# A change to a kernel

A Trainium2 kernel in Tile. Each change is traced through the code before it is run; then its result is given, and at the end why.

## The inputs

From the reference program:

~~~python
D_MODEL = 1024
BATCH = 1
SEQ = 512
DEPTH = 2
N_EVEN = (DEPTH + 1) // 2
N_ODD = DEPTH // 2
EPS = 1e-6
NEG_INF = -1e30
Q_BLOCK = 128
FOX_WIDTH = D_MODEL // 2
FOX_HEAD_DIM = 64
FOX_HEADS = FOX_WIDTH // FOX_HEAD_DIM
SC_WIDTH = D_MODEL - FOX_WIDTH
SC_GROUPS = SC_WIDTH // 64
SC_K = 3
AB_IN = 3 * FOX_WIDTH + FOX_HEADS + 3 * SC_WIDTH
LRU_WIDTH = D_MODEL
LRU_BW = 256
LRU_BLOCKS = LRU_WIDTH // LRU_BW
RG_CONV_K = 4
RG_C = 8.0
RG_MIN_RAD = 0.9
RG_MAX_RAD = 0.999
MEM_LEN = 256
MEM_HEADS = 4
MEM_HEAD_DIM = D_MODEL // MEM_HEADS
D_FF = ((8 * D_MODEL // 3 + 255) // 256) * 256
D_MIX = D_MODEL
POOL_WIDTH = D_MIX // 4
POOL_WINDOWS = (2, 4, 8, 16)
POOL_GROUP_DIM = POOL_WIDTH // len(POOL_WINDOWS)
NSA_WIDTH = D_MIX - POOL_WIDTH
N_Q_HEADS = 8
HEAD_DIM = NSA_WIDTH // N_Q_HEADS
N_KV_GROUPS = 2
HEADS_PER_GROUP = N_Q_HEADS // N_KV_GROUPS
KV_WIDTH = N_KV_GROUPS * HEAD_DIM
N_BRANCHES = 3
CMP_STRIDE = 16
CMP_BLOCK = 2 * CMP_STRIDE
SLC_BLOCK = 64
WINDOW = 512
def setup_inputs(seed=0):
    out = dict(first_inputs(seed))
    for name, value in second_inputs(seed + 1).items():
        if name != "x":
            out[name + "_2"] = value
    return out
def setup_inputs(seed=0):
    import zlib
    import numpy as np
    out = dict(_drawn_inputs(seed))
    spreads = {}
    factors = {'g_mix_post': 2.668,
     'g_cross_pre': 3.039,
     'g_cross_post': 2.722,
     'g_ffn_pre': 2.776,
     'g_ffn_post': 3.911,
     'c_conv_b': 3.164,
     'c_b_a': 39.359,
     'c_b_i': 8.0,
     'pool_scale_2': 22.623,
     'cmp_pos_k_2': 90.331,
     'cmp_k_w1_2': 2.841,
     'cmp_k_w2_2': 2.874,
     'cmp_pos_v_2': 33.072,
     'ln1_b_2': 3.445,
     'b_gate_2': 2.855}
    for name, (base, spread) in spreads.items():
        noise = np.random.default_rng([zlib.crc32(name.encode()), seed]).standard_normal(out[name].shape)
        drawn = base * np.exp(spread * noise) if base else spread * noise
        out[name] = jnp.asarray(drawn.astype(out[name].dtype))
    for name, factor in factors.items():
        out[name] = (out[name] * factor).astype(out[name].dtype)
    return out
~~~

## The kernel

This version passes the check below. Parts that the changes do not touch are left out, as marked.

~~~python
from contextlib import ExitStack
import numpy as np
import concourse.bass as bass
import concourse.tile as tile
from concourse import mybir
from concourse._compat import with_exitstack
F32 = mybir.dt.float32
F32R = mybir.dt.float32r
AF = mybir.ActivationFunctionType
OP = mybir.AluOpType
AX = mybir.AxisListType
P = 128
T = 512
NT = T // P
D = 1024
ND = D // P
DEPTH = 2
MEM = 256
NEG = -1e30
RMS_EPS = 1e-6
LN_EPS = 1e-5
ALPHA = (2.0 * DEPTH) ** 0.25
DFF = 2816
PARTS = ((0, 8), (8, 7), (15, 7))
FOXW = 512
HD2 = 96
GELU_C = 0.044715
GELU_S = 0.7978845608028654
UNIT = 512
AHEAD = 4
LOADS = 2
WBUFS = AHEAD + 4
def _cols(v):
    v = np.asarray(v).reshape(-1)
    return v.reshape(v.size // P, P).T
def _taps(w):
    w = np.asarray(w)
    return w.reshape(w.shape[0], -1, P).transpose(2, 0, 1).reshape(P, -1)
def _rep_heads(v):
    o = np.zeros((P, 1), np.float32)
    for j in range(4):
        o[32 * j:32 * j + 8, 0] = v
    return o
def _rows(a):
    o = np.zeros((P, a.shape[1]), np.float32)
    o[:a.shape[0]] = a
    return o
def _params():
    ent = []
    for l in range(DEPTH):
        for n in ("g_mix_pre", "g_mix_post", "g_cross_pre", "g_mem", "g_cross_post", "g_ffn_pre", "g_ffn_post"):
            ent.append(((n, l), ND, lambda i, n=n, l=l: _cols(i[n][l])))
    ent.append((("b_f",), 1, lambda i: _rep_heads(i["ab_b_f"][0])))
    ent.append((("ab_conv",), 12, lambda i: _taps(i["ab_conv_w"][0])))
    ent.append((("c_conv",), 32, lambda i: _taps(i["c_conv_w"][0])))
    for n in ("c_conv_b", "c_b_a", "c_b_i", "c_lam"):
        ent.append(((n,), ND, lambda i, n=n: _cols(i[n][0])))
    for l in range(DEPTH):
        for n in ("ln1_g_2", "ln1_b_2", "ln2_g_2", "ln2_b_2", "ln3_g_2", "ln3_b_2"):
            ent.append(((n, l), ND, lambda i, n=n, l=l: _cols(i[n][l])))
        ent.append((("b_gate", l), 24, lambda i, l=l: np.broadcast_to(i["b_gate_2"][l], (P, 24))))
        ent.append((("pool_scale", l), 2, lambda i, l=l: _cols(i["pool_scale_2"][l])))
        for n in ("cmp_pos_k_2", "cmp_pos_v_2"):
            ent.append(((n, l), 32, lambda i, n=n, l=l: _rows(i[n][l].T)))
        for n in ("cmp_k_w2_2", "cmp_v_w2_2"):
            ent.append(((n, l), HD2, lambda i, n=n, l=l: _rows(i[n][l])))
    q = np.arange(P)
    ent.append((("ident",), P, lambda i: np.eye(P, dtype=np.float32)))
    ent.append((("causal",), P, lambda i: np.where(q[:, None] >= q[None, :], 0.0, NEG).astype(np.float32)))
    ent.append((("hm8",), 8, lambda i: (q[:, None] % 32 == np.arange(8)[None, :]).astype(np.float32)))
    ent.append((("hm4",), 4, lambda i: np.where(q[:, None] // 32 == np.arange(4)[None, :], 0.5, 0.0).astype(np.float32)))
    win = np.where(q < 64, [[2], [8]], [[4], [16]]).astype(np.float32)
    ent.append((("invw",), 2, lambda i: (1.0 / win).T.astype(np.float32)))
    ent.append((("rc16",), 32, lambda i: (1.0 / np.minimum(np.arange(1, 17)[None, None, :], win.T[:, :, None])).reshape(P, 32).astype(np.float32)))
    t = np.arange(4)[None, :, None] * P + q[:, None, None]
    n = np.arange(32)[None, None, :]
    ok = ((16 * n + 31 <= t) & (n < 31)).reshape(P, P)
    ent.append((("cadd",), P, lambda i: np.where(ok, 0.0, NEG).astype(np.float32)))
    ent.append((("cmul",), P, lambda i: ok.astype(np.float32)))
    at, o = {}, 0
    for key, n, _ in ent:
        at[key] = (o, n)
        o += n
    return ent, at, o
def _kt(name, idx, rows, c0, cn):
    return tuple((name, idx, r, rn, c0, cn, 0, P * j) for j, (r, rn) in enumerate(rows))
def _full(k0, n, base=0, step=P):
    return [(base + (k0 + j) * step, step) for j in range(n)]
def _width(key):
    w = max(b[7] + b[5] for b in key)
    return w + (-w) % P if w < UNIT else w
def _pack(order, inp):
    out = np.zeros((len(order), P, UNIT), np.float32)
    for u, key in enumerate(order):
        for name, idx, r, rn, c, cn, to_r, to_c in key:
            out[u, to_r:to_r + rn, to_c:to_c + cn] = inp[name][idx][r:r + rn, c:c + cn]
    return out
class _Weights:
    def __init__(self, nc, pool, src, order, record):
        self.nc, self.pool, self.src, self.order, self.record = nc, pool, src, order, record
        self.loaded, self.split, self.used = 0, 0, 0
        self.stage, self.parts = {}, {}
        self.behind = lambda: None
    def _ahead(self, loads, splits):
        nc, pool = self.nc, self.pool
        n = len(self.order)
        while self.split < min(splits, n) or self.loaded < min(loads, n):
            if self.loaded < min(loads, n) and self.loaded - self.split <= LOADS:
                i = self.loaded
                w = _width(self.order[i])
                s = pool.tile([P, UNIT], F32, tag="ws", bufs=LOADS + 1, name=f"ws{i}")
# ... lines 112 to 118 left out
            h = pool.tile([P, UNIT], F32R, tag="wh", bufs=WBUFS, name=f"wh{i}")
            l = pool.tile([P, UNIT], F32R, tag="wl", bufs=WBUFS, name=f"wl{i}")
# ... lines 121 to 124 left out
    def start(self):
        if not self.record:
            self._ahead(LOADS + 1, 0)
    def take(self, key):
        i = self.used
        if self.record:
            self.order.append(key)
            self._ahead(i + 1, i + 1)
        else:
            assert self.order[i] == key, (i, key, self.order[i])
            self._ahead(i + 1 + AHEAD + LOADS, i + 1 + AHEAD)
        self.used += 1
        self.behind()
        return self.parts.pop(i)
def _run_all(gen):
    try:
        while True:
            next(gen)
    except StopIteration as e:
        return e.value
def _weave(main, fill, rate):
    due = 0.0
    for _ in main:
        due += rate
        while due >= 1.0:
            due -= 1.0
            next(fill, None)
    for _ in fill:
        pass
class _Sum(list):
    summed = False
class _Stages:
    def __init__(self):
        self.live = []
    def tick(self):
        self.live = [g for g in self.live if next(g, self) is not self]
    def add(self, gen):
        if next(gen, self) is not self:
            self.live.append(gen)
    def flush(self):
        while self.live:
            self.tick()
class _Core:
    def __init__(self, ctx, tc, w, pv, xT, memT, out, order, record):
        nc = self.nc = tc.nc
        self.tc = tc
        self.out_ap = out
        _, at, npv = _params()
        const = ctx.enter_context(tc.tile_pool(name="const", bufs=1))
        main = ctx.enter_context(tc.tile_pool(name="main", bufs=1))
        wpool = ctx.enter_context(tc.tile_pool(name="weights", bufs=1))
        self.tmp = ctx.enter_context(tc.tile_pool(name="tmp", bufs=1))
        self.psum = ctx.enter_context(tc.tile_pool(name="psum", bufs=1, space=bass.MemoryType.PSUM))
        ctx.enter_context(tc.manual_schedule())
        self.x = main.tile([P, ND, T], F32, name="x")
        self.hh = main.tile([P, ND, T], F32R, name="hh")
        self.hl = main.tile([P, ND, T], F32R, name="hl")
        self.y = main.tile([P, ND, T], F32, name="y")
        pvt = const.tile([P, npv], F32, name="pvt")
        self.pv = lambda *key: pvt[:, at[key][0]:at[key][0] + at[key][1]]
        self.memT = memT
        xv = xT.rearrange("(c p) t -> p c t", p=P)
        self.W = _Weights(nc, wpool, w, order, record)
        self.bg = _Stages()
        self.W.behind = self.bg.tick
        nc.sync.dma_start(self.x[:, 0], xv[:, 0])
        nc.sync.dma_start(pvt, pv)
        for c in range(1, ND):
            nc.sync.dma_start(self.x[:, c], xv[:, c])
        self.W.start()
        self.ones = const.tile([P, P], F32, name="ones")
        nc.vector.memset(self.ones, 1.0)
        self.avg = const.tile([P, P], F32, name="avg")
        nc.vector.memset(self.avg, 1.0 / P)
        self.half = const.tile([P, 4], F32, name="half")
        nc.vector.memset(self.half, -0.5)
        self.ident = self.pv("ident")
        self.identr = const.tile([P, P], F32R, name="identr")
        nc.vector.tensor_copy(self.identr, self.ident)
        self.causal = const.tile([P, P], F32R, name="causal")
        nc.vector.tensor_copy(self.causal, self.pv("causal"))
    def dump(self):
        for k in range(ND):
            self.nc.sync.dma_start(self.out_ap[k * P:(k + 1) * P, :], self.x[:, k])
    def t(self, tag="t", bufs=5, w=T, dt=F32):
        return self.tmp.tile([P, w], dt, tag=tag, bufs=bufs, name=tag)
    def s(self, w=8):
        return self.tmp.tile([P, 8], F32, tag="s", bufs=24, name="s")[:, :w]
    def ps(self, tag="ps"):
        return self.psum.tile([P, T], F32, tag=tag, bufs=6 if tag == "ps" else 2, name=tag)
    def lo(self, out, src, hi):
        self.nc.vector.tensor_tensor(out, src, hi.bitcast(F32), op=OP.subtract)
    def hi(self, out, src, scale=1.0):
        self.nc.scalar.activation(out, src, AF.Copy, scale=scale)
    def split(self, h, l, src):
        self.hi(h, src)
        self.lo(l, src, h)
    def mm3(self, ps, a, b, start, stop):
        (ah, al), (bh, bl) = a, b
        mm = self.nc.tensor.matmul
        mm(ps, ah, bh, start=start, stop=False)
        mm(ps, ah, bl, start=False, stop=False)
        mm(ps, al, bh, start=False, stop=stop)
    def h(self, k, rows=P, c0=0, c1=T):
        return self.hh[:rows, k, c0:c1], self.hl[:rows, k, c0:c1]
    def lin(self, keys, rhs, rows, M=P, N=T):
        ps = self.ps()
        k, K = 0, len(rows)
        for key in keys:
            wh, wl = self.W.take(key)
            for j in range(_width(key) // P):
                r = rows[k]
                c = slice(P * j, P * j + M)
                self.mm3(ps[:M, :N], (wh[:r, c], wl[:r, c]), rhs(k), k == 0, k == K - 1)
                k += 1
            yield
        return ps
    def lin_group(self, keysets, rhs, rows):
        pss = [self.ps() for _ in keysets]
        k, K = 0, len(rows)
        for keys in zip(*keysets):
            ws = [self.W.take(key) for key in keys]
            for j in range(_width(keys[0]) // P):
                r = rows[k]
                c = slice(P * j, P * j + P)
                for ps, (wh, wl) in zip(pss, ws):
                    self.mm3(ps, (wh[:r, c], wl[:r, c]), rhs(k), k == 0, k == K - 1)
                k += 1
        return pss
    def lin_keys(self, name, idx, c0, cn=P):
        return [_kt(name, idx, _full(k0, 4), c0, cn) for k0 in (0, 4)]
    def diag(self, col, n):
        d = self.t("diag", 1)
        for j in range(n):
            self.nc.vector.tensor_scalar(d[:, j * P:(j + 1) * P], self.ident, col[:, j:j + 1], None, op0=OP.mult)
        return d
    def bcast(self, col, n, tag):
        ps = self.ps(tag)
        self.nc.tensor.matmul(ps[:, :n * P], self.ones, self.diag(col, n)[:, :n * P], start=True, stop=True)
        return ps
    def compact(self, ps, accs, n):
        for j in range(n):
            for i, a in enumerate(accs):
                self.nc.tensor.matmul(ps[:, j:j + 1], a[:, j * P:(j + 1) * P], self.ones[:, :1],
                                      start=i == 0, stop=i == len(accs) - 1)
    def rstd(self, accs, n=NT):
        c = self.ps()
        self.compact(c, accs, n)
        v, r = self.s(n), self.s(n)
        self.nc.vector.tensor_scalar(v, c[:, :n], 1.0 / D, RMS_EPS, op0=OP.mult, op1=OP.add)
        self.nc.gpsimd.tensor_tensor(r, v, self.half[:, :n], op=OP.pow)
        return r
    def keep(self, ps, w=T, tag="R", bufs=2):
        r = self.t(tag, bufs)
        self.nc.scalar.activation(r[:, :w], ps[:, :w], AF.Copy)
        return r
    def sumsq(self, src, state):
        sq = self.t("sq", 2)
        self.nc.scalar.activation(sq[:, :src.shape[-1]], src, AF.Square)
        state.append(sq)
    def fold(self, state):
        if len(state) == 2:
            acc = state[0] if getattr(state, "summed", False) else self.t("acc", 1)
            state.summed = True
            self.nc.vector.tensor_tensor(acc, state[0], state[1], op=OP.add)
            state[:] = [acc]
    def prenorm_chunk(self, c, g, state):
        x = self.x[:, c]
        self.hi(self.hh[:, c], x, g[:, c:c + 1])
        self.nc.vector.scalar_tensor_tensor(self.hl[:, c], x, g[:, c:c + 1], self.hh[:, c].bitcast(F32),
                                            op0=OP.mult, op1=OP.subtract)
        self.fold(state)
        self.sumsq(x, state)
    def prenorm(self, g):
        state = _Sum()
        for c in range(ND):
            self.prenorm_chunk(c, g, state)
        return state
    def add_y(self, c, gp, R):
        t = self.t()
        self.nc.vector.scalar_tensor_tensor(t, self.y[:, c], gp[:, c:c + 1], R, op0=OP.mult, op1=OP.mult)
        self.nc.vector.tensor_tensor(self.x[:, c], self.x[:, c], t, op=OP.add)
    def residual(self, state, gp, g, fill=iter(()), hooks={}):
        next(fill, None)
        r = self.rstd(state)
        next(fill, None)
        next(fill, None)
        R = self.bcast(r, NT, "Y")
        for _ in fill:
            pass
        nxt = _Sum()
        for c in range(ND):
            if c in hooks:
                hooks[c]()
            self.add_y(c, gp, R)
            if g is not None:
                self.prenorm_chunk(c, g, nxt)
            else:
# ... lines 323 to 325 left out
    def out(self, name, idx, rows, order, rhs=None):
        K = len(order)
        keys = lambda m: [_kt(name, idx, [rows[k] for k in order[k0:k0 + 4]], m * P, P) for k0 in range(0, K, 4)]
        src = rhs or self.h
        get = lambda k: src(order[k], rows[order[k]][1])
        rn = [rows[k][1] for k in order]
        pss = self.lin_group([keys(m) for m in range(4)], get, rn)
        for m in range(ND):
            yield m, pss[m] if m < 4 else _run_all(self.lin(keys(m), get, rn))
    def y_out(self, gen, hooks={}):
        state = _Sum()
        for m, ps in gen:
            if m in hooks:
                hooks[m]()
            self.fold(state)
            self.sumsq(ps, state)
            self.nc.vector.tensor_copy(self.y[:, m], ps)
        return state
    def ffn(self, l, gate, up, down, R, done):
        nc = self.nc
        R = R if R is None else R
        with self.tc.tile_pool(name="ffn", bufs=1) as pool:
            for p, (j0, n) in enumerate(PARTS):
                hh = pool.tile([P, 8, T], F32R, tag="hidh", name=f"hidh{p}")
                hl = pool.tile([P, 8, T], F32R, tag="hidl", name=f"hidl{p}")
# ... lines 351 to 354 left out
                if p == 0:
                    first = self.lin_group([kg(0), ku(0), kg(1), ku(1)], self.h, rows)
                    if R is not None:
                        R = R()
                for j in range(n):
# ... lines 360 to 365 left out
                    g = pg
                    if R is not None:
                        g = self.t()
                        nc.vector.tensor_tensor(g, pg, R, op=OP.mult)
                    nc.scalar.activation(th, g, AF.Tanh, scale=0.5)
                    nc.vector.scalar_tensor_tensor(a, th, 1.0, g, op0=OP.add, op1=OP.mult)
                    nc.vector.tensor_tensor(b, a, pu, op=OP.mult)
                    if R is not None:
                        nc.vector.tensor_tensor(b, b, R, op=OP.mult)
                    self.split(hh[:, j], hl[:, j], b)
# ... lines 376 to 384 left out
        def done(m, ps, p):
            y = self.y[:, m]
            if p == 0:
                nc.scalar.activation(y, ps, AF.Copy, scale=0.5)
                return
            nc.vector.scalar_tensor_tensor(y, ps, 0.5, y, op0=OP.mult, op1=OP.add)
            if p == len(PARTS) - 1:
                self.fold(nxt)
                self.sumsq(y, nxt)
        self.ffn(l, ("w_ffn_gu", 0), ("w_ffn_gu", DFF), "w_ffn_down", g, done)
        return nxt
    def ffn2(self, l, n, ln):
        def done(m, ps, p):
            x = self.x[:, m]
            self.nc.vector.scalar_tensor_tensor(x, ps, 0.25, x, op0=OP.mult, op1=OP.add)
            if p == len(PARTS) - 1:
                ln.add(m)
        self.ffn(l, (f"ffn{n}_w_gate_2", 0), (f"ffn{n}_w_up_2", 0), f"ffn{n}_w_down_2", None, done)
class _LayerNorm:
    def __init__(self, core, pool):
        self.c, self.pool = core, pool
        self.d, self.sq = [], _Sum()
    def add(self, m):
        if m == 0:
            return
        if m == 1:
            ps = self.c.ps("Y")
            self.c.nc.tensor.matmul(ps, self.c.avg, self.c.x[:, 0], start=True, stop=True)
            self.shift = self.c.keep(ps)
            self._chunk(0)
        self._chunk(m)
    def _chunk(self, m):
        c = self.c
        x = c.x[:, m]
        c.nc.vector.tensor_tensor(x, x, self.shift, op=OP.subtract)
        if len(self.d) == 2:
            acc = self.d[0] if m > 2 else self.pool.tile([P, T], F32, tag="accs", name="accs")
            c.nc.vector.tensor_tensor(acc, self.d[0], self.d[1], op=OP.add)
            self.d = [acc]
        c.fold(self.sq)
        self.d.append(x)
        c.sumsq(x, self.sq)
    def finish(self, g, b, last=None):
# ... lines 428 to 438 left out
        R = c.bcast(r, NT, "Y")
        C = c.bcast(cc, NT, "Y")
        for k in range(ND):
            t = c.t()
            x = c.x[:, k]
            nc.vector.tensor_tensor(t, x, R, op=OP.mult)
            nc.vector.tensor_tensor(t, t, C, op=OP.subtract)
            f = c.t()
            nc.gpsimd.tensor_scalar(f, t, g[:, k:k + 1], b[:, k:k + 1], op0=OP.mult, op1=OP.add)
            if last is not None:
                nc.sync.dma_start(last[k * P:(k + 1) * P, :], f)
                continue
            nc.scalar.activation(c.hh[:, k], t, AF.Identity, scale=g[:, k:k + 1], bias=b[:, k:k + 1])
            c.lo(c.hl[:, k], f, c.hh[:, k])
            nc.gpsimd.tensor_scalar(x, f, ALPHA, 1.0, op0=OP.mult, op1=OP.mult)
def _pipe(jobs, ready=lambda n: None):
    st = _Stages()
    for n, job in enumerate(jobs):
        ready(n)
        st.tick()
        st.add(job)
        yield
    while st.live:
        st.tick()
        yield
class _Attention:
    def __init__(self, core, pool, stride, chunks, probs=5):
        self.c, self.pool, self.stride, self.chunks, self.probs = core, pool, stride, chunks, probs
    def tile(self, scores, i, n, turned, gate=None, last=None):
        c, nc = self.c, self.c.nc
        S = scores()
        m, z, r = c.s(1), c.s(1), c.s(1)
        p = self.pool.tile([P, n], F32, tag=f"p{n}" if self.chunks == 2 else "p", bufs=self.probs, name="p")
        nc.vector.tensor_reduce(m, S[:, :n], axis=AX.X, op=OP.max, negate=True)
        nc.scalar.activation(p, S[:, :n], AF.Exp, bias=m, accum_out=z)
        yield
        nc.vector.reciprocal(r, z)
        if gate is not None:
            nc.vector.tensor_tensor(r, r, gate, op=OP.mult)
        nc.gpsimd.tensor_scalar(p, p, r, 1.0, op0=OP.mult, op1=OP.mult)
        yield
        yield
        if i == 0:
            w = self.stride * (self.chunks - 1) + T
            turned[:] = [self.pool.tile([P, w], F32R, tag=f"pt{x}", name=f"pt{x}") for x in "hl"]
        self.turn(p, i, n // P, turned)
        yield
        if last is not None:
            last()
    def turn(self, p, i, n, turned):
        c, nc = self.c, self.c.nc
        ps = c.ps()
        for k in range(n):
            nc.tensor.transpose(ps[:, k * P:(k + 1) * P], p[:, k * P:(k + 1) * P], c.ident)
        src = ps[:, :n * P].rearrange("p (k q) -> p k q", q=P)
        view = []
        for pt in turned:
            base = pt[:, i * P:i * P + P]
            view.append(bass.AP(tensor=base.tensor, offset=base.offset, ap=[base.ap[0], [self.stride, n], [1, P]]))
        nc.scalar.activation(view[0], src, AF.Copy)
        c.lo(view[1], src, view[0])
    def keys(self, turned, k, q0):
        o = self.stride * k
        return [pt[:, o + q0:o + T] for pt in turned]
def fox(c, state):
    nc = c.nc
    name = "ab_w_in"
    with c.tc.tile_pool(name="fox", bufs=1) as pool:
        vh = pool.tile([P, NT, FOXW], F32R, name="vh")
        vl = pool.tile([P, NT, FOXW], F32R, name="vl")
        kz = [[[pool.tile([P, T], F32R, name=f"kz{i}{a}{x}") for x in "hl"] for a in "ab"] for i in range(2)]
# ... lines 510 to 513 left out
        stat = pool.tile([P, T], F32R, name="stat")
        nmov = pool.tile([P, T], F32, name="nmov")
# ... lines 516 to 529 left out
        R = c.keep(c.bcast(r, NT, "Y"))
# ... lines 531 to 536 left out
        def forget():
            bf = c.pv("b_f")
            z, e, a, s2 = (pool.tile([P, T], F32, tag="p", bufs=4, name="p") for _ in range(4))
# ... lines 540 to 569 left out
        def project(p):
# ... lines 571 to 573 left out
            q[p] = [pool.tile([P, T], F32R, tag=f"q{x}", bufs=2, name=f"q{x}") for x in "hl"]
# ... lines 575 to 584 left out
        def short(m):
            o = 3 * FOXW + 8
            cu = pool.tile([P, T + 2], F32, tag="cu", bufs=2, name="cu")
# ... lines 588 to 603 left out
        def filling():
            for p in range(1, 4):
                yield from project(p)
                yield from short(p)
# ... lines 608 to 610 left out
        c.bg.flush()
        at = _Attention(c, pool, 384, NT, 4)
        mv, pt = {}, {}
        def moving(h):
            mv[h] = pool.tile([P, T], F32R, tag="mv", bufs=2, name="mv")
            nc.gpsimd.tensor_scalar(mv[h], nmov, c.pv("hm8")[:, h:h + 1], 1.0, op0=OP.mult, op1=OP.mult)
        def job(h, i):
            p, a = divmod(h, 2)
            n = (i + 1) * P
            turned = pt.setdefault(h, [])
            def scores():
                S = c.ps()
                w = slice(i * P, n)
                kh, kl = kz[p % 2][a]
                c.mm3(S[:, :n], (q[p][0][:, w], q[p][1][:, w]), (kh[:, :n], kl[:, :n]), True, False)
                nc.tensor.matmul(S[:, :n], stat[:, w], mv[h][:, :n], start=False, stop=False)
                nc.tensor.matmul(S[:, w], c.identr, c.causal, start=False, stop=True)
                return S
            def values():
                ps = c.ps("Y")
                w = slice(p * P, p * P + P)
                for k in range(NT):
                    c.mm3(ps[:, k * P:], (vh[:, k, w], vl[:, k, w]), at.keys(turned, k, k * P), k == 0, k == NT - 1)
                half = slice(64 * a, 64 * a + 64)
                nc.scalar.activation(c.y[half, p], ps[half], AF.Copy)
            return at.tile(scores, i, n, turned, None, values if i == NT - 1 else None)
        fill = filling()
        jobs = [job(h, i) for h in range(8) for i in range(NT)]
        def ready(n):
            if n % NT == 2 and n // NT < 7:
                moving(n // NT + 1)
            while state_["pairs"] * 8 <= n:
                next(fill, None)
        moving(0)
        _weave(_pipe(jobs, ready), fill, 1.1)
        order = [4, 5, 6, 7, 0, 1, 2, 3]
        for k in order:
            c.split(c.hh[:, k], c.hl[:, k], c.y[:, k])
    return c.out("ab_w_out", 0, _full(0, ND), order)
class _Memory:
    def __init__(self, c, l, pool):
        self.c, self.l, self.pool = c, l, pool
        nc = c.nc
        g = c.pv("g_mem", l)
        self.h = [pool.tile([P, ND, MEM], F32R, name=f"mem{x}") for x in "hl"]
        src = c.memT.rearrange("(c p) t -> p c t", p=P)
        acc = pool.tile([P, MEM], F32, name="macc")
        for k in range(ND):
            m = c.t()
            nc.gpsimd.dma_start(m[:, :MEM], src[:, k])
            m = m[:, :MEM]
            c.hi(self.h[0][:, k], m, g[:, k:k + 1])
            nc.vector.scalar_tensor_tensor(self.h[1][:, k], m, g[:, k:k + 1], self.h[0][:, k].bitcast(F32),
                                           op0=OP.mult, op1=OP.subtract)
            if k == 0:
                nc.scalar.activation(acc, m, AF.Square)
                continue
            sq = c.t("sq", 2)[:, :MEM]
            nc.scalar.activation(sq, m, AF.Square)
            nc.vector.tensor_tensor(acc, acc, sq, op=OP.add)
        self.state = [acc]
    def factors(self):
        c, nc, pool = self.c, self.c.nc, self.pool
        self.r = c.rstd(self.state, 2)
        self.rk = pool.tile([P, 2], F32, name="rk")
        nc.vector.tensor_copy(self.rk, self.r)
        self.R = pool.tile([P, MEM], F32, name="Rm")
        nc.scalar.activation(self.R, c.bcast(self.r, 2, "Y")[:, :MEM], AF.Copy)
        self.k, self.v, self.raw = {}, {}, {}
    def project(self, h):
# ... lines 681 to 683 left out
        for m in range(2):
            pk.append((yield from c.lin(c.lin_keys("w_xkv", self.l, h * 256 + m * P), mem, [P] * ND, N=MEM)))
        pv = [c.ps(), c.ps()]
        for k0 in range(0, ND, 2):
# ... lines 688 to 696 left out
    def take_k(self, h):
        c, nc = self.c, self.c.nc
        pk = self.raw[h][0]
        self.k[h] = [self.pool.tile([P, 2, MEM], F32R, tag=f"k{x}", bufs=2, name=f"k{x}") for x in "hl"]
        for m in range(2):
            t = c.t()[:, :MEM]
            nc.vector.tensor_tensor(t, pk[m][:, :MEM], self.R, op=OP.mult)
            c.split(self.k[h][0][:, m], self.k[h][1][:, m], t)
    def take_v(self, h):
        c, nc = self.c, self.c.nc
        pv = self.raw.pop(h)[1]
        self.v[h] = [self.pool.tile([P, 2, MEM], F32R, tag=f"v{x}", bufs=2, name=f"v{x}") for x in "hl"]
        for t in range(2):
            vh, vl = self.v[h]
            r = self.rk[:, t:t + 1]
            c.hi(vh[:, t], pv[t][:, :MEM], r)
            nc.vector.scalar_tensor_tensor(vl[:, t], pv[t][:, :MEM], r, vh[:, t].bitcast(F32),
                                           op0=OP.mult, op1=OP.subtract)
def cross(c, l, mem, state, pool):
# ... lines 716 to 719 left out
    def keep_q(h, pss):
        q[h] = [pool.tile([P, 2, T], F32R, tag=f"q{x}", bufs=2, name=f"q{x}") for x in "hl"]
        for m, ps in enumerate(pss):
            t = c.t()
            nc.vector.tensor_tensor(t, ps, Rs, op=OP.mult)
            c.split(q[h][0][:, m], q[h][1][:, m], t)
    pss = c.lin_group([qk(m) for m in range(4)], c.h, rows)
    Rs = c.t("R", 2)
    nc.scalar.activation(Rs, c.bcast(c.rstd(state), NT, "Y"), AF.Copy, scale=1.0 / 16)
    keep_q(0, pss[:2])
    keep_q(1, pss[2:])
    done = {"h": 1}
    def filling():
        for h in range(1, 4):
            yield from mem.project(h)
            mem.take_k(h)
            mem.take_v(h)
            done["h"] = h + 1
            if h < 3:
                pss = []
                for m in range(2):
                    pss.append((yield from c.lin(qk(2 * (h + 1) + m), c.h, rows)))
                keep_q(h + 1, pss)
    at = _Attention(c, pool, T, 2)
    pt = {}
    def job(h, i):
        turned = pt.setdefault(h, [])
        def scores():
            S = c.ps()
            w = slice(i * P, i * P + P)
            for m in range(2):
                a = [x[:, m, w] for x in q[h]]
                b = [x[:, m] for x in mem.k[h]]
                c.mm3(S[:, :MEM], a, b, m == 0, m == 1)
            return S
        def values():
            for d in range(2):
                ps = c.ps("Y")
                w = slice(d * P, d * P + P)
                for k in range(2):
                    c.mm3(ps, [x[:, k, w] for x in mem.v[h]], at.keys(turned, k, 0), k == 0, k == 1)
                nc.scalar.activation(c.y[:, 2 * h + d], ps, AF.Copy)
        return at.tile(scores, i, MEM, turned, None, values if i == NT - 1 else None)
    fill = filling()
    jobs = [job(h, i) for h in range(4) for i in range(NT)]
    def ready(n):
        while done["h"] * NT <= n:
            next(fill, None)
    _weave(_pipe(jobs, ready), fill, 2.2)
    for k in range(ND):
        c.split(c.hh[:, k], c.hl[:, k], c.y[:, k])
# ... lines 771 to 786 left out
def rglru(c, state):
    nc = c.nc
    rows = [P] * ND
    with c.tc.tile_pool(name="lru", bufs=1) as pool:
        m4 = pool.tile([P, ND], F32, name="m4")
        m2 = pool.tile([P, ND], F32, name="m2")
        ba = pool.tile([P, ND], F32, name="ba")
        bi = pool.tile([P, ND], F32, name="bi")
# ... lines 795 to 804 left out
        def convolve(m, ps):
            b, j = divmod(m, 2)
            if j == 0:
                us[b] = [pool.tile([P, 2, T], F32R, tag=f"u{x}", bufs=2, name=f"u{x}") for x in "hl"]
            up = pool.tile([P, T + 3], F32, tag="up", bufs=2, name="up")
            nc.gpsimd.memset(up[:, :3], 0.0)
            nc.vector.tensor_tensor(up[:, 3:], ps, R, op=OP.mult)
            v = u[m] = pool.tile([P, T], F32, tag="u", bufs=5, name="u")
# ... lines 813 to 817 left out
        def gates(b):
# ... lines 819 to 830 left out
            for m in range(2):
# ... lines 832 to 834 left out
                a[o] = pool.tile([P, T], F32, tag="a", bufs=5, name="a")
                tt[o] = pool.tile([P, T], F32, tag="tt", bufs=5, name="tt")
                g[o] = pool.tile([P, T], F32, tag="g", bufs=5, name="g")
# ... lines 838 to 841 left out
                nc.vector.scalar_tensor_tensor(g[o], a[o], 1.0, g[o], op0=OP.add, op1=OP.mult)
        def scan(chunks):
            for o in chunks:
                nc.scalar.activation(tt[o], tt[o], AF.Sqrt)
            for o in chunks:
                nc.vector.tensor_tensor(g[o], g[o], tt[o], op=OP.mult)
                nc.vector.tensor_tensor_scan(c.y[:, o], a[o], g[o], 0.0, op0=OP.mult, op1=OP.add)
        def gate(m):
            ps = _run_all(c.lin(gkeys(m), c.h, rows))
            v, s, w = c.t(), c.t(), c.t()
            nc.vector.tensor_tensor(v, ps, R, op=OP.mult)
            nc.scalar.activation(s, v, AF.Square, scale=GELU_C ** 0.5)
            nc.vector.scalar_tensor_tensor(s, s, 1.0, v, op0=OP.add, op1=OP.mult)
            nc.scalar.activation(w, s, AF.Tanh, scale=GELU_S)
            nc.vector.scalar_tensor_tensor(w, w, 1.0, v, op0=OP.add, op1=OP.mult)
            nc.vector.tensor_tensor(c.y[:, m], c.y[:, m], w, op=OP.mult)
        pss = c.lin_group([ukeys(m) for m in range(4)], c.h, rows)
        R = c.keep(c.bcast(c.rstd(state), NT, "Y"))
# ... lines 860 to 878 left out
    return c.out("c_w_out", 0, _full(0, ND), list(range(ND)))
def nsa(c, l, ln):
    nc = c.nc
    name = "w_in_2"
    rows = [P] * ND
    H = slice(0, HD2)
    scale = HD2 ** -0.5
    with c.tc.tile_pool(name="nsa", bufs=1) as pool:
        pair = lambda shape, n: [pool.tile(shape, F32R, name=f"{n}{x}") for x in "hl"]
        kk = {b: pair([P, 2, T], f"k{b}") for b in "sw"}
        v = pair([P, NT, 384], "v")
        kc = pair([P, 2, 32], "kc")
        vc = [pair([P, NT, HD2], f"vc{g}") for g in range(2)]
        gates = pool.tile([P, NT, 24], F32, name="gates")
        ypool = pool.tile([P, 2, T], F32, name="ypool")
        col = {"kc": 1024, "vc": 1216, "s": 1408, "w": 1792}
        hkeys = lambda c0: c.lin_keys(name, l, c0, HD2)
        q, at_job = {}, [0]
        def keep(b, g):
            ps = yield from c.lin(hkeys(col[b] + HD2 * g), c.h, rows)
            c.split(kk[b][0][H, g], kk[b][1][H, g], ps[H])
        def queries(h):
            while at_job[0] < 9 * (h - 1):
                yield
            ps = yield from c.lin(hkeys(256 + HD2 * h), c.h, rows)
            q[h] = [pool.tile([P, T], F32R, tag=f"q{x}", bufs=2, name=f"q{x}") for x in "hl"]
            c.hi(q[h][0][H], ps[H], scale)
            nc.vector.scalar_tensor_tensor(q[h][1][H], ps[H], scale, q[h][0][H].bitcast(F32),
                                           op0=OP.mult, op1=OP.subtract)
        def filling():
            for h in range(1, 8):
                yield from queries(h)
                if h == 1:
                    yield from keep("s", 1)
                    yield from keep("w", 1)
        fill = queries(0)
        with c.tc.tile_pool(name="cmp", bufs=1) as cmp:
            pss = c.lin_group([hkeys(col[n] + HD2 * g) for n in ("kc", "vc") for g in range(2)], c.h, rows)
            raw = c.y
            ab = {}
            def blocks(src, pos):
                for half in range(2):
                    ab[half] = [cmp.tile([P, 16, 62], F32R, tag=f"b{half}{x}", name=f"b{half}{x}") for x in "hl"]
                    for g in range(2):
                        t = c.t()[H, :496].rearrange("p (l n) -> p l n", n=31)
                        s = src[g][H].rearrange("p (n l) -> p l n", l=16)[:, :, half:half + 31]
                        ps = pos[H, 16 * half:16 * half + 16, None].to_broadcast([HD2, 16, 31])
                        nc.vector.tensor_tensor(t, s, ps, op=OP.add)
                        h, lw = (x[H, :, 31 * g:31 * g + 31] for x in ab[half])
                        c.split(h, lw, t)
            def compress(n, box):
                keys = [_kt(n, l, _full(l0, 4, 0, HD2), 0, HD2) for l0 in range(0, 32, 4)]
                rhs = lambda i: [x[H, i % 16] for x in ab[i // 16]]
                ps = yield from c.lin(keys, rhs, [HD2] * 32, M=HD2, N=62)
                box.append(gelu(ps))
            def gelu(ps):
                x, s, th = ps[H, :62], c.t()[H, :62], c.t()[H, :62]
                hg = cmp.tile([P, 2, 32], F32, tag="hg", bufs=2, name="hg")
                nc.vector.memset(hg, 0.0)
                nc.scalar.activation(s, x, AF.Square, scale=GELU_C ** 0.5)
                nc.vector.scalar_tensor_tensor(s, s, 1.0, x, op0=OP.add, op1=OP.mult)
                nc.scalar.activation(th, s, AF.Tanh, scale=GELU_S)
                nc.vector.scalar_tensor_tensor(hg[H, :, :31], th.rearrange("p (g n) -> p g n", g=2), 1.0,
                                               x.rearrange("p (g n) -> p g n", g=2), op0=OP.add, op1=OP.mult)
                return hg
# ... lines 944 to 959 left out
            def pool_sums(m, ps):
                z = [cmp.tile([P, 16 + T], F32, tag=f"z{i}", name=f"z{i}") for i in range(2)]
# ... lines 962 to 979 left out
                dd = [cmp.tile([P, T], F32R, tag=f"d{x}", name=f"d{x}") for x in "hl"]
                c.split(dd[0], dd[1], d)
                return dd
            def pool_mix(m, dd):
                wh, wl = c.W.take(tuple(("pool_w_2", (l, 2 * m + i), 0, 64, 0, 64, 64 * i, 64 * i) for i in range(2)))
                ps = c.ps()
                c.mm3(ps, (wh[:, :P], wl[:, :P]), dd, True, True)
                nc.scalar.activation(ypool[:, m], ps, AF.Copy, scale=c.pv("pool_scale", l)[:, m:m + 1])
            box = []
            def dense():
                yield from keep("s", 0)
                yield from keep("w", 0)
# ... lines 992 to 999 left out
            src = ps[H, :64].rearrange("p (g n) -> p g n", g=2)
            c.hi(kc[0][H], src, 0.5)
            nc.vector.scalar_tensor_tensor(kc[1][H], src, 0.5, kc[0][H].bitcast(F32), op0=OP.mult, op1=OP.subtract)
            ps = _run_all(c.lin(c.lin_keys(name, l, P), c.h, rows))
            pool_mix(0, dd)
            dd = pool_sums(1, ps)
            _weave(compress("cmp_v_w1_2", box), fill, 0.25)
            pool_mix(1, dd)
            hg = box.pop()
            ps = c.ps()
            for g in range(2):
                for b in range(4):
                    nc.tensor.matmul(ps[32 * b:32 * b + 32, HD2 * g:HD2 * g + HD2], hg[H, g],
                                     c.pv("cmp_v_w2_2", l)[H], start=True, stop=True)
            for g in range(2):
                for b in range(4):
                    w = c.pv("hm4")[:, b:b + 1]
                    s = ps[:, HD2 * g:HD2 * g + HD2]
                    c.hi(vc[g][0][:, b], s, w)
                    nc.vector.scalar_tensor_tensor(vc[g][1][:, b], s, w, vc[g][0][:, b].bitcast(F32),
                                                   op0=OP.mult, op1=OP.subtract)
        with c.tc.tile_pool(name="attend", bufs=1) as ap:
            at = _Attention(c, ap, 384, NT)
            pt, yp = {}, {}
            def job(h, b, i):
                g = h // 4
                n = (i + 1) * P
                br = {"s": 1, "w": 2}[b]
                turned = pt.setdefault((h, b), [])
                def scores():
                    S = c.ps()
                    w = slice(i * P, n)
                    c.mm3(S[:, :n], [x[H, w] for x in q[h]], [x[H, g, :n] for x in kk[b]], True, False)
                    nc.tensor.matmul(S[:, w], c.identr, c.causal, start=False, stop=True)
                    return S
                def values():
                    if b == "s":
                        yp[h] = c.ps("Y")
                    ps = yp[h]
                    w = slice(192 * (br - 1) + HD2 * g, 192 * (br - 1) + HD2 * g + HD2)
                    for k in range(NT):
                        c.mm3(ps[H, k * P:], [x[:, k, w] for x in v], at.keys(turned, k, k * P), b == "s" and k == 0,
                              b == "w" and k == NT - 1)
                    if b == "w":
                        nc.scalar.activation(c.y[H, h], ps[H], AF.Copy)
                gate = gates[:, i, 3 * h + br:3 * h + br + 1]
                return at.tile(scores, i, n, turned, gate, values if i == NT - 1 else None)
            def compressed(h):
                g = h // 4
                S = c.ps()
                for i in range(NT):
                    c.mm3(S[:, 32 * i:32 * i + 32], [x[H, i * P:i * P + P] for x in q[h]],
                          [x[H, g] for x in kc], True, True)
                e = ap.tile([P, NT, 32], F32, tag="e", bufs=2, name="e")
                ef = e.rearrange("p t n -> p (t n)")
                m, z = c.s(4), c.s(4)
                bc = lambda x: x[:, :, None].to_broadcast([P, NT, 32])
                nc.vector.tensor_tensor(ef, S[:, :P], c.pv("cadd"), op=OP.add)
                nc.vector.tensor_reduce(m, e, axis=AX.X, op=OP.max)
                nc.vector.tensor_tensor(e, e, bc(m), op=OP.subtract)
                nc.scalar.activation(ef, ef, AF.Exp)
                yield
                nc.vector.tensor_tensor(ef, ef, c.pv("cmul"), op=OP.mult)
                nc.vector.tensor_reduce(z, e, axis=AX.X, op=OP.add)
                nc.vector.tensor_scalar(z, z, 1e-30, None, op0=OP.max)
                nc.vector.reciprocal(z, z)
                nc.vector.tensor_tensor(z, z, gates[:, :, 3 * h], op=OP.mult)
                nc.vector.tensor_tensor(e, e, bc(z), op=OP.mult)
                yield
                yield
                ps = c.ps()
                nc.tensor.transpose(ps[:, :P], ef, c.ident)
                pc = [ap.tile([P, P], F32R, tag=f"pc{x}", bufs=2, name=f"pc{x}") for x in "hl"]
                c.split(pc[0], pc[1], ps[:, :P])
                yield
                for i in range(NT):
                    c.mm3(yp[h][H, i * P:i * P + P], [x[:, i] for x in vc[g]], pc, False, False)
            jobs = []
            for h in range(8):
                jobs += [job(h, "s", i) for i in range(NT)] + [compressed(h)] + [job(h, "w", i) for i in range(NT)]
            fill = filling()
            def ready(n):
                at_job[0] = n
                while n // 9 not in q:
                    next(fill)
            _weave(_pipe(jobs, ready), fill, 0.35)
        with c.tc.tile_pool(name="mix", bufs=1) as mix:
            ph, pl = (mix.tile([P, 2, T], F32R, name=f"p{x}") for x in "hl")
            for m in range(2):
                c.split(ph[:, m], pl[:, m], ypool[:, m])
            for k in range(8):
                c.split(c.hh[H, k], c.hl[H, k], c.y[H, k])
            def src(k, r):
                return c.h(k, r) if k < 8 else (ph[:, k - 8], pl[:, k - 8])
            table = [(256 + HD2 * h, HD2) for h in range(8)] + [(0, P), (P, P)]
            for m, ps in c.out("w_out_2", l, table, [8, 9] + list(range(8)), src):
                x = c.x[:, m]
                nc.vector.tensor_tensor(x, ps, x, op=OP.add)
                ln.add(m)
def _program(c, stages):
    pv = c.pv
    n = 0
    def stop():
        nonlocal n
        n += 1
        return stages is not None and n >= stages
    out = c.out_ap
    state = c.prenorm(pv("g_mix_pre", 0))
    for l in range(DEPTH):
        gen = fox(c, state) if l == 0 else rglru(c, state)
        with c.tc.tile_pool(name="cross", bufs=1) as pool:
# ... lines 1111 to 1125 left out
    with c.tc.tile_pool(name="norm", bufs=1) as pool:
        for l in range(DEPTH):
# ... lines 1128 to 1140 left out
            ln.finish(pv("ln3_g_2", l), pv("ln3_b_2", l), out if end else None)
            if stop() and not end:
                return c.dump()
@with_exitstack
def kernel_body(ctx: ExitStack, tc: tile.TileContext, w, pv, xT, memT, out, order, record=False, stages=None):
    c = _Core(ctx, tc, w, pv, xT, memT, out, order, record)
    _program(c, stages)
def _build(units, order, record, stages=None):
    import concourse.bacc as _bacc
    nc = _bacc.Bacc("TRN2", target_bir_lowering=False, num_devices=1)
    _, _, npv = _params()
    dram = lambda n, shape, kind="ExternalInput": nc.dram_tensor(n, shape, F32, kind=kind).ap()
    w = dram("w", (units, P, UNIT))
    pv = dram("pv", (P, npv))
    xT = dram("xT", (D, T))
    memT = dram("memT", (D, MEM))
    out = dram("out", (D, T), "ExternalOutput")
    with tile.TileContext(nc) as tc:
        kernel_body(tc, w, pv, xT, memT, out, order, record, stages)
    return nc
def _arrays(order, inp):
    ent, at, npv = _params()
    pv = np.zeros((P, npv), np.float32)
    for key, n, f in ent:
        pv[:, at[key][0]:at[key][0] + n] = f(inp)
    return {"w": _pack(order, inp), "pv": pv, "xT": np.ascontiguousarray(inp["x"][0].T),
            "memT": np.ascontiguousarray(inp["mem"][0].T)}
def kernel(**inputs):
    from concourse.bass_utils import run_bass_kernel_spmd as _run
    inp = {k: np.asarray(v) for k, v in inputs.items()}
    order = []
    _build(4096, order, True)
    nc = _build(len(order), order, False)
    r = _run(nc, [_arrays(order, inp)], core_ids=[0])
    return np.ascontiguousarray(r.results[0]["out"].T)[None]
~~~

## The check

Each version is built for the chip and then run in the instruction-level simulator with its race detector on. The run must end, and the outputs must be finite and agree with the reference within bounds. A version can fail by a data race, a semaphore race, a deadlock, NaN or inf, wrong values, a read of memory that it has not written, or a refusal by the build. The simulator fills memory that was never written with NaN and refuses most reads of bytes that still belong to an earlier tile. Tile gives a tile its slot at its first write; tiles of one tag take their slots in the order in which the code first writes them, while other ready work may be reordered; a deadlock over slots is found when the kernel is built.

## Change 1, to the kernel above

~~~diff
--- before.py
+++ after.py
@@ -462,8 +462,9 @@
         st.tick()
         yield
 class _Attention:
-    def __init__(self, core, pool, stride, chunks, probs=5):
+    def __init__(self, core, pool, stride, chunks, probs=5, late=0):
         self.c, self.pool, self.stride, self.chunks, self.probs = core, pool, stride, chunks, probs
+        self.late = late
     def tile(self, scores, i, n, turned, gate=None, last=None):
         c, nc = self.c, self.c.nc
         S = scores()
@@ -476,13 +477,14 @@
         if gate is not None:
             nc.vector.tensor_tensor(r, r, gate, op=OP.mult)
         nc.gpsimd.tensor_scalar(p, p, r, 1.0, op0=OP.mult, op1=OP.mult)
-        yield
-        yield
+        for _ in range(self.probs - 2):
+            yield
         if i == 0:
             w = self.stride * (self.chunks - 1) + T
             turned[:] = [self.pool.tile([P, w], F32R, tag=f"pt{x}", name=f"pt{x}") for x in "hl"]
         self.turn(p, i, n // P, turned)
-        yield
+        for _ in range(1 + self.late):
+            yield
         if last is not None:
             last()
     def turn(self, p, i, n, turned):
@@ -740,7 +742,7 @@
                 for m in range(2):
                     pss.append((yield from c.lin(qk(2 * (h + 1) + m), c.h, rows)))
                 keep_q(h + 1, pss)
-    at = _Attention(c, pool, T, 2)
+    at = _Attention(c, pool, T, 2, 4)
     pt = {}
     def job(h, i):
         turned = pt.setdefault(h, [])
@@ -898,7 +900,7 @@
             ps = yield from c.lin(hkeys(col[b] + HD2 * g), c.h, rows)
             c.split(kk[b][0][H, g], kk[b][1][H, g], ps[H])
         def queries(h):
-            while at_job[0] < 9 * (h - 1):
+            while at_job[0] < 10 * (h - 1) + 4:
                 yield
             ps = yield from c.lin(hkeys(256 + HD2 * h), c.h, rows)
             q[h] = [pool.tile([P, T], F32R, tag=f"q{x}", bufs=2, name=f"q{x}") for x in "hl"]
@@ -1019,7 +1021,7 @@
                     nc.vector.scalar_tensor_tensor(vc[g][1][:, b], s, w, vc[g][0][:, b].bitcast(F32),
                                                    op0=OP.mult, op1=OP.subtract)
         with c.tc.tile_pool(name="attend", bufs=1) as ap:
-            at = _Attention(c, ap, 384, NT)
+            at = _Attention(c, ap, 384, NT, 5, 1)
             pt, yp = {}, {}
             def job(h, b, i):
                 g = h // 4
@@ -1065,23 +1067,25 @@
                 nc.vector.reciprocal(z, z)
                 nc.vector.tensor_tensor(z, z, gates[:, :, 3 * h], op=OP.mult)
                 nc.vector.tensor_tensor(e, e, bc(z), op=OP.mult)
-                yield
-                yield
+                for _ in range(3):
+                    yield
                 ps = c.ps()
                 nc.tensor.transpose(ps[:, :P], ef, c.ident)
                 pc = [ap.tile([P, P], F32R, tag=f"pc{x}", bufs=2, name=f"pc{x}") for x in "hl"]
                 c.split(pc[0], pc[1], ps[:, :P])
+                yield
                 yield
                 for i in range(NT):
                     c.mm3(yp[h][H, i * P:i * P + P], [x[:, i] for x in vc[g]], pc, False, False)
             jobs = []
             for h in range(8):
                 jobs += [job(h, "s", i) for i in range(NT)] + [compressed(h)] + [job(h, "w", i) for i in range(NT)]
+                jobs.append(iter(()))
             fill = filling()
             def ready(n):
                 at_job[0] = n
-                while n // 9 not in q:
-                    next(fill)
+                while n // 10 not in q:
+                    next(fill, None)
             _weave(_pipe(jobs, ready), fill, 0.35)
         with c.tc.tile_pool(name="mix", bufs=1) as mix:
             ph, pl = (mix.tile([P, 2, T], F32R, name=f"p{x}") for x in "hl")
~~~

### Trace

1. Hunks in order.
- `_Attention.__init__`: new `late=0`, stored.
- `tile`: the yields before `turn` become `probs - 2`, and the yields before `last()` become `1 + late`. Touches tags `p`/`p256`, `pth`/`ptl` (bufs 1), and PSUM `ps` (6) and `Y` (2).
- `cross`: `probs` 5 to 4, so tag `p256` has 4 slots.
- `queries`: gate `10*(h-1)+4`; tags `qh`/`ql`, bufs 2.
- `nsa`: `probs` 5, `late` 1.
- `compressed`: 3 yields before the transpose, 2 before the final `mm3`; tags `e`, `pch`/`pcl` (bufs 2), `yp[h]`.
- jobs: an empty iterator per head (10 jobs a head); `ready` uses `n // 10` and `next(fill, None)`.

2. Pipe timing. At step n, `_pipe` runs `ready(n)`, ticks live jobs oldest first, then adds job n up to its first yield. `fox` and `cross` have probs 4 and late 0: softmax at n, scaling at n+1, `turn` at n+3, `last` at n+4, as before. In `nsa`: `turn` at n+4, `last` at n+6. `compressed` added at n: scaling n+1, transpose n+4, `mm3` n+6. The empty iterator returns `self` from `next(gen, self)` and never joins `live`.

3. Does `p256` with 4 slots suffice in `cross`? Job n writes `p` at step n, and its last read is `turn` at n+3. Job n+4 reuses that slot at step n+4, after the read. Four tiles are live in four slots. `chunks == 2` keeps the tag `p256`. In `nsa`, `p` of job n is read at n+4 and job n+5 writes at n+5, with 5 slots; the compressed and empty jobs take no `p`, which adds slack.

4. Is `pt` (one slot per tag) released before the next branch writes it? Head h, base B=10h.
- s jobs are at B..B+3, with turns at B+4..B+7. `values` for s runs at B+9 and reads `pt[(h,"s")]`.
- w job 0 is added at B+5 and turns at B+9, allocating and writing a new `pth`/`ptl`. Within tick B+9, s job 3 (added at B+3) is older than w job 0, so `values` is issued first and the write follows the last read.
- w jobs are at B+5..B+8, with turns at B+9..B+12. `values` for w runs at B+14.
- The next head's s job 0 is added at B+10 and turns at B+14, again after the older w job 3 in that tick. The empty job supplies this step; with 9 jobs the turn would fall at B+13, ahead of the read.
- Last head: B=70, w `values` at step 84, reached by `while st.live` after job 79.

5. Are unwritten parts of `pt` read? `values` reads `keys(turned,k,k*P)`, columns 384k+128k to 384k+512. Job i writes 384k+128i for k ≤ i. For k=1, columns 512..895 come from i=1,2,3. All four turns precede `values`, so each column read has been written.

6. Order on `yp[h]`. `values` for s at B+9 creates `yp[h] = c.ps("Y")` with `start` on k=0 covering `ps[H, 0:512]`. `compressed` is added at B+4 and its `mm3` runs at B+10, after `yp[h]` exists. The w `values` at B+14 accumulates and copies out. The Trainium skill, PSUM page, says a first matmul clears the written-bits of its bank on the quadrants it writes. `yp[h+1]` starts at B+19 in the other `Y` slot, after the copy at B+14, and each tile is 2 KiB, a whole bank. `vc[g][:, i]` gives 96 output partitions, matching `H`. No second start lands inside the group.

7. `e` and `pc`. `e` of head h is written at B+4 and last read at B+8. `pc` is written at B+8 and read at B+10. The next head's tiles come ten steps later, with 2 slots each.

8. PSUM tag `ps`, 6 slots. `S` is written and read (reduce, exp) in one step, and so is the tile in `turn`. The long-lived one is the `lin` tile in the filler: written over two advances, read on the third. At rate 0.35 that spans about six steps, with about two `ps` tiles written per step. If slots rotated strictly, the sixth later tile would wait on a read issued after it. Tile takes slots from a free pool, and only this one tile stays live while the short ones release within their step. The same span existed at rate 0.35 in the passing version, where `queries` ran ungated from step 9(h-1); the count of live tiles stays at three or fewer out of six.

9. Is the `q` slot free before `q[h]` is written? `q[h]` takes the slot of `q[h-2]`. That tile is last read by the scores of w job 3 of head h-2, at step 10(h-2)+8. The gate opens at 10(h-1)+4, six steps later, so the write follows the read.

10. Can `ready` spin for ever in Python? At n=10h it needs `q[h]`, with `at_job[0]=10h ≥ 10h-6`, so the gate is open and at most a few `next` calls produce it. Earlier queries are already in `q`. The maximum n is 79, giving 7, and `q[7]` is set before `filling` ends. `q[0]` comes from the earlier `fill = queries(0)`, woven with `compress`; its gate `0 < -6` is false. The tail `for _ in fill` runs with `at_job[0]=79 ≥ 64`.

11. Are `kk[b][:, 1]` written before head 4 reads them at n=40? `filling` runs `keep("s",1)` and `keep("w",1)` right after `queries(1)` and before `queries(2)`. `ready(20)` forces `q[2]`, so both keeps are issued by step 20. Timeline: the gate opens at step 4, `q[1]` is forced by step 10, and the keeps take about five more advances.

12. Weights. The `W.take` order is the same in the record and the real build, since both follow the same Python. Each `lin` uses its pair before it yields, so no `wh`/`wl` slot is held across steps.

13. Tag `s`, 24 slots. `m`, `z`, `r` are used by n+1, and the compressed `m`, `z` by B+5; the later yields hold none of them. Space shrinks by one 1 KiB `p256` slot, and `nsa` keeps 5 `p` slots. No new operands or instructions appear.

14. Weighing. No step found a read before its write, a slot cycle or a broken accumulation group. The riskiest new access is the write of the single-slot `pth`/`ptl` by `turn` in the same tick as the previous branch's `values`, at B+9 and B+14. It is closed by `self.live = [g for g in self.live ...]`, which ticks the older job first, together with `jobs.append(iter(()))`. The residual risk is a slot deadlock on `ps` or the weights under the manual schedule, where part of `_ahead` is left out. The version is expected to pass.

Verdict before the run: it passes the check (chance of passing: 85 in 100).

### Result

The version passed the check.

## Why change 1 passed

A near version deadlocked:

~~~text
DeadlockException: Deadlock detected!
Tile ws105_3539 (needed by I-3540, InstDMACopy from kernel.py::112) is waiting for a slot of tag 'ws' of pool 'weights' (bufs=3); all of that tag's slots are held by ws102_3426, ws103_3482, ws104_3501.
Tile vh_3419 (needed by I-3421, InstActivation from kernel.py::218) is waiting for a slot of tag 'vh' (without tag= or offset=, a tile's tag is its name) of pool 'cross' (bufs=2); all of that tag's slots are held by vh_2653, vh_3089.
If the tiles on a line above must be live at the same time, raise bufs= for their tag or give some of them another tag.
  line 1176, in kernel: _build(4096, order, True)
[cut]
~~~

From that version to this one:

~~~diff
--- before.py
+++ after.py
@@ -743,5 +743,5 @@
                     pss.append((yield from c.lin(qk(2 * (h + 1) + m), c.h, rows)))
                 keep_q(h + 1, pss)
-    at = _Attention(c, pool, T, 2)
+    at = _Attention(c, pool, T, 2, 4)
     pt = {}
     def job(h, i):
~~~

In `cross` the head-value tiles `vh`/`vl` have `bufs=2`, so `take_v(2)` needs head 0's slot. Only head 0's `values` frees it, run as `last()` of job 3. The change makes `probs` set timing too: `for _ in range(self.probs - 2): yield`.

With `_Attention(c, pool, T, 2, 4)`, job 3 turns at step 6 and runs `values` at step 7. `ready(8)`, through `while done["h"] * NT <= n`, forces `take_v(2)` afterwards; for head 1 the steps are 11 and 12. That the 2.2 weave does not arrive earlier depends on yields in `project` that are left out.

The near version keeps the default `probs=5`, which moves `values` to step 8. `_pipe` calls `ready(n)` before `st.tick()`, so the write `c.hi(vh[:, t], ...)` is issued ahead of the read that frees its slot. The message matches: I-3421 waits for a `vh` slot, held by vh_2653 and vh_3089, likely heads 0 and 1. The `ws` wait is likely a consequence: weight splits (lines left out) stall behind it, and the query matmuls ahead of `values` with them.

The code and the message show that under `tc.manual_schedule()` a write into a full tag, issued ahead of its holder's last read, can deadlock the build. The original kernel was protected by two fixed yields. The near version yields no program.

On a chip. No chip run of this version is shown, and a pass in the simulator leaves that open.

The trace in hindsight. Step 2 decided it: with probs 4, `last` stays at n+4 in `cross`. The trace never tied that to `vh`; step 3 treated the 4 as a slot count and step 14 ranked `pth`/`ptl` riskiest. The margin on `vh` is one step.

Step 12 is false in "no `wh`/`wl` slot is held across steps": `self._ahead(i + 1 + AHEAD + LOADS, i + 1 + AHEAD)` splits 4 pairs ahead in the real build, held until taken. It also rested on left-out lines of `_ahead`. Step 8 leaned on the passing version and on assumed slot allocation. Its count of three or fewer live `ps` tiles covers `nsa` only: in `cross`, `project` keeps the two `pk` and two `pv` tiles until `take_k` and `take_v`. The pass settles the doubts on `ps` and weight slots for this build.

To carry over. When a parameter that sized a buffer also starts to set a pipeline delay, recompute the step of the last read at every call site, defaults included. Compare it with the step at which the filler is forced to rewrite each two-slot tag that the read frees.
